# A change to a kernel

A Trainium2 kernel in Tile. Each change is traced through the code before it is run; then its result is given, and at the end why.

## The inputs

From the reference program:

~~~python
D_MODEL = 1024
BATCH = 1
SEQ = 1024
DEPTH = 1
CHUNK = 64
MLSTM_HEADS = 8
MLSTM_HEAD_DIM = D_MODEL // MLSTM_HEADS
MLSTM_WIDTH = MLSTM_HEADS * MLSTM_HEAD_DIM
MLSTM_CONV = 4
GATE_SOFT_CAP = 15.0
HGRN_HEADS = 8
HGRN_EXPAND = D_MODEL // HGRN_HEADS
HGRN_HEAD_DIM = D_MODEL // HGRN_HEADS
HGRN_KEY_WIDTH = HGRN_HEADS * HGRN_EXPAND
HGRN_WIDTH = HGRN_HEADS * HGRN_HEAD_DIM
HGRN_BLOCK = 16
D_FF = 2816
FFN_CONV = 3
RMS_EPS = 1e-6
NEG_BIG = -1e30
PROJ_COLS = (2 * MLSTM_WIDTH, MLSTM_WIDTH, MLSTM_WIDTH, MLSTM_HEADS, MLSTM_HEADS,
             HGRN_KEY_WIDTH, HGRN_KEY_WIDTH, HGRN_WIDTH, HGRN_WIDTH, D_MODEL, D_MODEL)
PROJ_WIDTH = sum(PROJ_COLS)
OFF_MLSTM_F = 4 * MLSTM_WIDTH + MLSTM_HEADS
kernel_name = 'hybrid_mlstm_hgrn2_convffn_adaln'
_first_inputs = setup_inputs
_narrow_inputs = setup_inputs
~~~

The reference program's inputs, by name, type and shape:

~~~text
x: float32 [1, 1024, 1024]
c: float32 [1, 1024]
ada_w: float32 [1, 1024, 6144]
ada_b: float32 [1, 6144]
mix_norm_w: float32 [1, 1024]
in_w: float32 [1, 1024, 10256]
in_b: float32 [1, 10256]
mlstm_conv_w: float32 [1, 4, 2048]
mlstm_conv_b: float32 [1, 2048]
mlstm_norm_w: float32 [1, 1024]
hgrn_lower_bounds: float32 [1, 1024]
hgrn_norm_w: float32 [1, 1024]
out_w: float32 [1, 1024, 1024]
ffn_norm_w: float32 [1, 1024]
ffn_up_w: float32 [1, 1024, 5632]
ffn_conv_w: float32 [1, 3, 5632]
ffn_conv_b: float32 [1, 5632]
ffn_down_w: float32 [1, 2816, 1024]
final_norm_w: float32 [1024]
~~~

## The kernel

This version passes the check below. Parts that the changes do not touch are left out, as marked.

~~~python
import heapq
from contextlib import ExitStack
import concourse.bass as bass
import concourse.tile as tile
from concourse import mybir
from concourse._compat import with_exitstack
F32 = mybir.dt.float32
F32R = mybir.dt.float32r
U8 = mybir.dt.uint8
AF = mybir.ActivationFunctionType
OP = mybir.AluOpType
P = 128
D = 1024
S = 1024
NT = S // P
KD = D // P
NH = 8
DFF = 2816
NF = DFF // P
# ... lines 20 to 22 left out
OFF_Q, OFF_K, OFF_V, OFF_O, OFF_I = 0, 1024, 2048, 3072, 4096
OFF_HQ, OFF_HF, OFF_HV, OFF_HG, OFF_GA, OFF_GB = 4112, 5136, 6160, 7184, 8208, 9232
# ... lines 25 to 27 left out
NJ = NF // 2
# ... lines 29 to 34 left out
FR0 = 1
AT1 = 5
AT = 6
LO = 4
DN0 = 150
DNPACE = 16
FR = 14
# ... lines 42 to 51 left out
def trunk(ctx, tc, x, c, ada_w, ada_b, mix_norm_w, in_w, in_b, mlstm_conv_w, mlstm_conv_b,
# ... lines 53 to 55 left out
    PE, ACT, DVE, POOL, SP = nc.tensor, nc.scalar, nc.vector, nc.gpsimd, nc.sync
    PSUM = bass.MemoryType.PSUM
    ctx.enter_context(tc.manual_schedule())
    consts = ctx.enter_context(tc.tile_pool(name="consts", bufs=1))
    hpool = ctx.enter_context(tc.tile_pool(name="hpool", bufs=1))
    wpool = ctx.enter_context(tc.tile_pool(name="wpool", bufs=RING))
    small = ctx.enter_context(tc.tile_pool(name="small", bufs=2))
    vso = ctx.enter_context(tc.tile_pool(name="vso", bufs=1))
    vv = ctx.enter_context(tc.tile_pool(name="vv", bufs=1))
    mm = ctx.enter_context(tc.tile_pool(name="mm", bufs=4, space=PSUM))
# ... lines 66 to 76 left out
    zd = [[tc.dram_tile([P, D], F32, name=f"zdram{j}_{i}") for i in range(4)] for j in range(NJ)]
    x2d, out2d = x[0], out[0]
    inw, upw, downw, outw, adaw = in_w[0], ffn_up_w[0], ffn_down_w[0], out_w[0], ada_w[0]
    def mm_bank():
        return mm.tile([P, 512], F32, name="mmb")
    def sd_bank():
        return sd.tile([P, 512], F32, name="sdb")
    clock = {"slot": 0, "seq": 0}
    tasks = []
    def spawn(gen, delay=0):
        clock["seq"] += 1
        heapq.heappush(tasks, (clock["slot"] + delay, clock["seq"], gen))
    def step():
        due, _, gen = heapq.heappop(tasks)
# ... lines 91 to 94 left out
    def tick():
        clock["slot"] += 1
        while tasks and tasks[0][0] <= clock["slot"]:
            step()
    def force(cond):
        while not cond():
            step()
# ... lines 102 to 107 left out
    def run(gen):
        for _ in gen:
            tick()
    ident = consts.tile([P, P], F32, name="ident")
    ones = consts.tile([P, P], F32, name="ones")
# ... lines 113 to 116 left out
    POOL.affine_select(out=ident, in_=ident, compare_op=OP.not_equal, fill=1.0, base=0,
                       pattern=[[-1, P]], channel_multiplier=1)
# ... lines 119 to 126 left out
    def rows_to_cols(dst, r, n):
        ps = sd_bank()
        PE.transpose(ps[:, :n], r[:n, :], ident[:n, :n])
        DVE.tensor_copy(dst, ps[:, :n])
    def rstd_into(dst, ms, scale):
        n = dst.shape[-1]
        DVE.tensor_scalar(dst, ms, scale, EPS, op0=OP.mult, op1=OP.add)
        POOL.tensor_tensor(out=dst, in0=dst, in1=nhalf[:, :n], op=OP.pow)
    hi_T = hpool.tile([P, KD, S], F32R, name="hiT")
    lo_T = hpool.tile([P, KD, S], F32R, name="loT")
    class Stream:
# ... lines 138 to 141 left out
        def add(self, srcs, k, n, ready=None):
            self.items.append((srcs, k, n, ready))
            self.wpos.append(len(self.items) - 1)
            return len(self.wpos) - 1
        def load(self):
            i = self.nload
            self.nload += 1
            srcs, k, n, ready = self.items[i]
            if ready is not None:
                force(ready)
            t = wpool.tile([P, WIDE], F32, name="wraw", bufs=RAW)
            v = t[:, :k * n].rearrange("p (k n) -> p k n", k=k)
            for lo, ln, src in srcs:
                SP.dma_start(out=v[:, :, lo:lo + ln], in_=src)
            self.raw[i] = t
        def split(self):
            self.split_hi()()
        def split_hi(self):
            i = self.nsplit
            self.nsplit += 1
            while self.nload <= i:
                self.load()
            _, k, n, _ = self.items[i]
            t = self.raw.pop(i)[:, :k * n]
            hi = wpool.tile([P, WIDE], F32R, name="whi")
            lo = wpool.tile([P, WIDE], F32R, name="wlo")
            ACT.activation(hi[:, :k * n], t, AF.Copy)
            self.parts[i] = (hi[:, :k * n].rearrange("p (k n) -> p k n", k=k),
                             lo[:, :k * n].rearrange("p (k n) -> p k n", k=k))
            def split_lo(eng=DVE):
                eng.tensor_tensor(out=lo[:, :k * n], in0=t, in1=hi[:, :k * n].bitcast(F32),
                                  op=OP.subtract)
            return split_lo
        def ahead(self, w):
            w = min(w + RING, len(self.wpos) - 1)
            last = self.wpos[w]
# ... lines 178 to 187 left out
        def get(self, w):
            if self.wpos[w] not in self.parts:
                self.ahead(w - RING)
            return self.parts[self.wpos[w]]
    st = Stream()
    def col_src(wm, col, n):
        return wm.rearrange("(k p) n -> p k n", p=P)[:, :, col:col + n]
    def tok_items(wm, col, extra=None):
# ... lines 196 to 206 left out
    def tok_block(items, evac, ncols=512, before=None, seq=tuple(range(NT)), after=None):
        segs = [(0, 512)] if ncols == 512 else [(0, 264), (264, 264)]
        for t in seq:
            if before is not None:
                before(t)
            ps = [mm_bank() for _ in segs]
            ts = slice(t * P, (t + 1) * P)
            for k in range(KD):
                whi, wlo = st.get(items[k // 2])
                for a, w in ((hi_T, whi), (hi_T, wlo), (lo_T, whi)):
                    for b, (o, n) in zip(ps, segs):
                        PE.matmul(b[:, :n], lhsT=a[:, k, ts], rhs=w[:, k % 2, o:o + n],
                                  start=(k == 0 and a is hi_T and w is whi),
                                  stop=(k == KD - 1 and a is lo_T))
                if k % 2 == 1 and t == seq[-1]:
                    if after is not None:
                        after(k // 2)
                    else:
                        st.after(items[k // 2], DEFER * (k // 2))
                if k < KD - 1:
                    yield
            evac(t, ps)
            yield
    def feat_half(item, half):
        whi, wlo = st.get(item)
        ps = mm_bank()
# ... lines 233 to 242 left out
        for half in range(2):
# ... lines 244 to 248 left out
    plan = {}
    modc = consts.tile([P, 16], F32, name="modc")
    cs = consts.tile([P, KD], F32, name="csil")
    def ada_rest():
        def load(i):
            blk, q = divmod(i, 4)
            t = ev.tile([P, 2, 256], F32, name="araw")
            SP.dma_start(out=t, in_=col_src(adaw, 2 * D + blk * 256, 256)[:, 2 * q:2 * q + 2, :])
            return t
        nxt = load(0)
        for blk in range(16):
            a = ev.tile([P, 256], F32, name="adaacc", bufs=1)
            for q in range(4):
                cur = nxt
                if blk * 4 + q < 63:
                    nxt = load(blk * 4 + q + 1)
                yield APACE
                for kk in range(2):
                    col = cs[:, q * 2 + kk:q * 2 + kk + 1]
                    if q == 0 and kk == 0:
                        DVE.tensor_scalar(a, cur[:, kk, :], col, None, op0=OP.mult)
                    else:
                        DVE.scalar_tensor_tensor(a, cur[:, kk, :], col, a, op0=OP.mult, op1=OP.add)
            yield APACE
            vec, part = divmod(blk, 4)
            ps = sd_bank()
            if vec in (0, 3):
                PE.matmul(ps[:, :256], lhsT=ones, rhs=a, start=True, stop=True)
                DVE.tensor_copy(a[0:1, :], ps[0:1, :256])
                SP.dma_start(out=gate_dram[vec // 3:vec // 3 + 1, part * 256:part * 256 + 256], in_=a[0:1, :])
            else:
                for j in range(2):
                    PE.matmul(ps[:, j:j + 1], lhsT=a[:, j * P:(j + 1) * P], rhs=ones[:, 0:1],
                              start=True, stop=True)
                o = (vec - 1) * 8 + part * 2
                DVE.tensor_copy(modc[:, o:o + 2], ps[:, 0:2])
        ada_done.append(1)
    ada_done = []
    def dn_combine():
        for j in range(NJ):
            r = pw.tile([P, 2, D], F32, name="dnr")
            for i in range(2):
                f = 2 * j + i
                SP.dma_start(out=r[:, i, :], in_=downw[f * P:(f + 1) * P, :])
            yield DNPACE
            while not dn_ok:
                yield 4
            b11, b12, b21, b22 = (r[:, i, n * 512:n * 512 + 512] for i in range(2) for n in range(2))
            combine(POOL, b11, b12, b11)
            combine(POOL, b12, b22, b12)
            yield 12
            while not dn_ok:
                yield 4
            combine(POOL, b22, b22, b11)
            combine(POOL, b21, b21, b22)
            yield 10
            SP.dma_start(out=td[j], in_=r)
            yield 10
        dn_done.append(1)
    dn_ok, dn_done = [], []
    def combine(eng, o, x, y, op=OP.subtract):
        eng.tensor_tensor(out=o, in0=x, in1=y, op=op)
# ... lines 311 to 315 left out
    for g in range(2):
        for kind, ov, oo, og in (("A", OFF_V, OFF_O, OFF_GA), ("B", OFF_HV, OFF_HG, OFF_GB)):
            first = kind == "A" and g == 0
# ... lines 319 to 335 left out
    gmix = consts.tile([P, KD], F32, name="gmix")
    smix = consts.tile([P, 16], F32, name="smix")
    gff = consts.tile([P, KD], F32, name="gff")
    sff = consts.tile([P, KD], F32, name="sff")
    def transposed(src, hf):
        ps = sd_bank()
        for j in range(4):
            PE.transpose(ps[:, j * P:(j + 1) * P], src[:, (hf * 4 + j) * P:(hf * 4 + j + 1) * P], ident)
        return ps.rearrange("p (j t) -> p j t", j=4)
    def modulate(t, d, gain, shift, pvs, eng=(ACT, DVE), hfs=(0, 1)):
        ts = slice(t * P, (t + 1) * P)
        for hf in hfs:
            ks = slice(hf * 4, hf * 4 + 4)
            for j in range(4):
                k = hf * 4 + j
                if eng[hf] is ACT:
                    ACT.activation(d[:, k, :], pvs[hf][:, j, :], AF.Identity, bias=shift[:, k:k + 1],
                                   scale=gain[:, k:k + 1])
                else:
                    DVE.tensor_scalar(d[:, k, :], pvs[hf][:, j, :], gain[:, k:k + 1], shift[:, k:k + 1],
                                      op0=OP.mult, op1=OP.add)
            ACT.activation(hi_T[:, ks, ts], d[:, ks, :], AF.Copy)
    def modulate_lo(t, d, hfs=(0, 1)):
        ts = slice(t * P, (t + 1) * P)
        for hf in hfs:
            ks = slice(hf * 4, hf * 4 + 4)
            DVE.tensor_tensor(out=lo_T[:, ks, ts], in0=d[:, ks, :], in1=hi_T[:, ks, ts].bitcast(F32),
                              op=OP.subtract)
    def bias_tile(off, extra=None):
        b = ev.tile([P, 528], F32, name="bias")
        ACT.dma_start(out=b[:, :512], in_=bcast_row(in_b, off, 512))
        if extra is not None:
            ACT.dma_start(out=b[:, 512:528], in_=bcast_row(in_b, extra, 16))
        return b
# ... lines 370 to 374 left out
    def v_evac(v, bias, first):
        def f(t, ps):
            b3 = bias[:, :512].rearrange("p (h d) -> p h d", h=4)
            if not first:
                DVE.tensor_add(v[:, t, :, 0:P], ps[0].rearrange("p (h d) -> p h d", h=4), b3)
                return
            DVE.tensor_add(v[:, t, 0:2, 0:P], ps[0][:, :256].rearrange("p (h d) -> p h d", h=2),
                           b3[:, 0:2])
            DVE.tensor_add(v[:, t, 2, 0:8], ps[0][:, 256:264], bias[:, 256:264])
            DVE.tensor_add(v[:, t, 2, 8:P], ps[1][:, 0:120], bias[:, 264:384])
            DVE.tensor_add(v[:, t, 3, 0:P], ps[1][:, 120:248], bias[:, 384:512])
            DVE.tensor_add(gpre[:, t, :], ps[1][:, 248:264], bias[:, 512:528])
        return f
    def small_columns():
# ... lines 389 to 396 left out
        for i, (_, dst) in enumerate(jobs):
# ... lines 398 to 411 left out
        POOL.affine_select(out=negm, in_=negm, compare_op=OP.is_ge, fill=NEG, base=0,
                           pattern=[[1, P]], channel_multiplier=-1)
# ... lines 414 to 424 left out
        for i, m in enumerate((2, 8, 32)):
# ... lines 426 to 428 left out
            between(mf[:, 0:96].rearrange("p (b q j) -> p b q j", q=3, j=m),
                    ones[:, 0:96].rearrange("p (b q j) -> p b q j", q=3, j=m), 4 * m,
                    (nb, [[-m, 3], [0, m]]), 0, m)
            between(mf[:, 96:128].rearrange("p (b j) -> p b j", j=m),
                    ones[:, 0:32].rearrange("p (b j) -> p b j", j=m), 4 * m, (nb, [[0, m]]), m, m)
            between(mf[:, 128:192].rearrange("p (b j) -> p b j", j=2 * m),
                    ones[:, 0:64].rearrange("p (b j) -> p b j", j=2 * m), 4 * m, (nb, [[0, 2 * m]]), 0, m)
            POOL.tensor_copy(lmask[:, 64 + i * 192:256 + i * 192], mf[:, 0:192])
    def gate_math(tmp):
# ... lines 438 to 441 left out
        POOL.affine_select(out=triu, in_=ones, compare_op=OP.is_ge, fill=0.0, base=0,
                           pattern=[[1, P]], channel_multiplier=-1)
        ACT.activation(th, gpre, AF.Tanh, scale=1.0 / CAP)
        DVE.tensor_scalar(li, th[:, :, 0:8], CAP, None, op0=OP.mult)
        ACT.activation(e, th[:, :, 8:16], AF.Exp, scale=-CAP)
        DVE.tensor_scalar(u, e, 1.0, None, op0=OP.add)
        ACT.activation(lf, u, AF.Ln)
        DVE.scalar_tensor_tensor(w, u, 1.0, e, op0=OP.subtract, op1=OP.subtract)
# ... lines 450 to 453 left out
        pb = sd_bank()
        lf2 = lf.rearrange("p t h -> p (t h)")
        PE.matmul(pb[:, 0:64], lhsT=triu, rhs=lf2, start=True, stop=True)
        pl = sd_bank()
        PE.matmul(pl[:, 0:64], lhsT=ones, rhs=lf2, start=True, stop=True)
# ... lines 459 to 465 left out
        ACT.activation(ebl.rearrange("p t h -> p (t h)"), pl[:, 0:64], AF.Exp)
        yield 4
        pt = sd_bank()
        PE.transpose(pt[0:64, 0:P], bc, ident)
        bt = tmp[0:64, 512:640]
        DVE.tensor_copy(bt, pt[0:64, 0:P])
        ACT.dma_start(out=bc_dram, in_=bt)
    def xload(sp, t, q):
        xt = sp.tile([P, D], F32, name="xt0", bufs=4)
        q.dma_start(out=xt, in_=x2d[t * P:(t + 1) * P, :])
        return xt
    def xsquare(xt, junk):
        s = small.tile([P, 2], F32, name="xss", bufs=4)
        ACT.activation(junk, xt, AF.Square, accum_out=s[:, 0:1])
        return s
    def xT_tile(sp):
        return sp.tile([P, KD, P], F32, name="xT", bufs=3)
    def xscale(xt, s):
        rstd_into(s[:, 1:2], s[:, 0:1], 1.0 / D)
        DVE.tensor_scalar(xt, xt, s[:, 1:2], None, op0=OP.mult)
    with tc.tile_pool(name="start", bufs=1) as sp:
        r0 = sp.tile([P, P], F32, name="r0")
        r1 = sp.tile([P, P], F32, name="r1")
        p1 = sp.tile([P, 32], F32, name="p1")
        n0 = load_rows(SP, r0, [(c, 0, 8)])
# ... lines 491 to 583 stand in the diff
        return hd.tile(shape, dt, name=tag, bufs=2 if tag in ("q", "k") else 1)
    bq = lambda j: bcols[:, j:j + 1]
    convw = lambda tap, j: bcols[:, 48 + tap * 16 + j:49 + tap * 16 + j]
    def conv_head(j, scale, dst):
        pre = hdt([P, 1028], "pre")
        POOL.memset(pre[:, 0:3], 0.0)
        acc = hdt([P, 1028], "acc")
        def work(half):
            hs = slice(half * 512, half * 512 + 512)
            o = half * 512
            for tap in range(3):
                DVE.scalar_tensor_tensor(acc[:, hs], pre[:, o + tap:o + tap + 512], convw(tap, j),
                                         acc[:, hs], op0=OP.mult, op1=OP.add)
                if tap < 2:
                    yield 1
            ACT.activation(dst[:, hs], acc[:, hs], AF.Sigmoid)
            yield 2
            DVE.scalar_tensor_tensor(dst[:, hs], acc[:, hs], scale, dst[:, hs], op0=OP.mult, op1=OP.mult)
        def f(half, ps):
            o = half * 512
            ACT.activation(pre[:, 3 + o:515 + o], ps, AF.Identity, bias=bq(j))
            ACT.activation(acc[:, o:o + 512], ps, AF.Identity, bias=cb3[:, j:j + 1], scale=convw(3, j))
            spawn(work(half), 1)
        return f
    CG = ((0, 1, 2), (3, 4, 5), (6, 7))
    side_done = set()
    def out_mult(so, inited, hl, c0, n, src):
        i = 0
        while i < n:
            is_in = (hl, c0 + i) in inited
            j = i
            while j < n and ((hl, c0 + j) in inited) == is_in:
                inited.add((hl, c0 + j))
                j += 1
            sv = so[:, c0 + i:c0 + j, hl * P:(hl + 1) * P]
            if is_in:
                DVE.tensor_mul(sv, sv, src[:, i:j])
            else:
                DVE.tensor_copy(sv, src[:, i:j])
            i = j
    def mlstm_side(key, prev, hl, h, qx, k, R, prev_fin, inited, ss, den, a):
        while (prev is not None and prev not in side_done) or not (prev_fin is None or prev_fin):
# ... lines 626 to 631 left out
        q, qt = qx[:, 0:S], qx[:, S:2 * S]
        ACT.activation(qt, row2, AF.Exp)
        POOL.tensor_tensor(out=row, in0=row, in1=negm.unsqueeze(1).to_broadcast([P, NT, P]), op=OP.add)
        yield 4
        POOL.tensor_tensor(out=qt, in0=qt, in1=q, op=OP.mult)
        kt = hdt([P, NT, P], "kt")
        for b in range(2):
            ps = sd_bank()
# ... lines 640 to 671 left out
        for cg in CG:
# ... lines 673 to 679 left out
            pv = ps[:, :n * 129].rearrange("p (t d) -> p t d", t=n)
# ... lines 681 to 687 left out
    def hq_evac(h, qx):
        def f(half, ps):
            d = qx.rearrange("p (t x) -> p t x", t=NT)[:, half * 4:half * 4 + 4, 0:P]
            pv = ps.rearrange("p (t x) -> p t x", t=4)
# ... lines 692 to 699 left out
    def hgrn_side(key, prev, hl, h, qx, f, R, prev_fin, inited, ss, a):
        yield 1
        while (prev is not None and prev not in side_done) or not (prev_fin is None or prev_fin):
# ... lines 703 to 708 left out
        for hf in range(2):
# ... lines 710 to 759 left out
        for hf, h in enumerate(halves):
# ... lines 761 to 821 left out
        for b in range(2):
# ... lines 823 to 829 left out
            pv = ps.rearrange("p (t d) -> p t d", t=4)
# ... lines 831 to 837 left out
    def gate_evac(so, inited, bias, silu):
        def f(t, ps):
# ... lines 840 to 846 left out
            while hl < 4:
# ... lines 848 to 853 left out
                dst = g if is_in else so[:, t, :]
# ... lines 855 to 868 left out
        DVE.scalar_tensor_tensor(den, den, 1.0, r, op0=OP.max, op1=OP.max)
# ... lines 870 to 874 left out
    def split_cols(ps, hf, t):
        ts = slice(t * P, (t + 1) * P)
        pv = ps.rearrange("p (j t) -> p j t", j=4)
        hv = hi_T[:, hf * 4:hf * 4 + 4, ts]
        ACT.activation(hv, pv, AF.Copy)
        DVE.tensor_tensor(out=lo_T[:, hf * 4:hf * 4 + 4, ts], in0=pv, in1=hv.bitcast(F32),
                          op=OP.subtract)
    yt_done = set()
    def gate_row(i, vec, gv, gb):
        SP.dma_start(out=gv, in_=bass.AP(tensor=gate_dram.tensor, offset=gate_dram.offset + i * D,
                                         ap=[[0, P], [1, D]]))
        SP.dma_start(out=gb, in_=bcast_row(ada_b, vec * D, D))
        POOL.tensor_tensor(out=gv, in0=gv, in1=gb, op=OP.add)
        return gv
    def mix_round(g, kind, v, prev_fin):
        A = kind == "A"
        first = A and g == 0
        last = not A and g == 1
# ... lines 893 to 916 left out
        if not first:
# ... lines 918 to 922 left out
            b1 = bias_tile((OFF_V if A else OFF_HV) + g * 512)
# ... lines 924 to 937 left out
        nrm = ev.tile([P, 528], F32, name="bias")[:, :512]
# ... lines 939 to 942 left out
        def fin_load(t):
            rows = slice(t * P, (t + 1) * P)
# ... lines 945 to 953 left out
        def fin_scale(t):
            rows = slice(t * P, (t + 1) * P)
# ... lines 956 to 1026 left out
        ACT.activation(junk, src, AF.Square, accum_out=ss1[:, n, t:t + 1])
    def o_evac(n, seq):
        xts, at = {}, {t: i for i, t in enumerate(seq)}
        def xload(t):
            xt = hdt([P, 1028], "pre" if at[t] % 2 else "acc")
            SP.dma_start(out=xt[:, :512], in_=x2d[t * P:(t + 1) * P, n * 512:n * 512 + 512])
            xn = None
            if n == 1:
                xn = hdt([P, S], "row" if at[t] % 2 else "kt")
                SP.dma_start(out=xn[:, :512], in_=x1_dram[t][:, :512])
            xts[t] = xt, xn
        def f(t, ps):
# ... lines 1039 to 1042 left out
            xt, xn = xts[t]
# ... lines 1044 to 1059 left out
    fz = fzs.enter_context(tc.tile_pool(name="fz", bufs=1, side="right", reuse_waits="tile"))
# ... lines 1061 to 1083 left out
        modulate(t, d, gff, sff, [transposed(xn, hf) for hf in range(2)])
        SP.dma_start(out=h2_dram[:, :, t * P:t * P + P], in_=d)
# ... lines 1086 to 1096 left out
        DVE.tensor_tensor(out=l, in0=src, in1=h.bitcast(F32), op=OP.subtract)
# ... lines 1098 to 1123 left out
    def s1_chain():
# ... lines 1125 to 1129 left out
        for k in range(4):
            yield from s1_build(k)
# ... lines 1132 to 1134 left out
        s_chained.append(1)
    s_chained = []
    uraw, tmps, parts = {}, {}, {}
    def up_load(f):
        r = []
        for j in (f, NF + f):
            w = wpool.tile([P, WIDE], F32, name="wraw", bufs=RAW)[:, :KD * P]
            w = w.rearrange("p (k n) -> p k n", k=KD)
            SP.dma_start(out=w, in_=col_src(upw, j * P, P))
            r.append(w)
# ... lines 1145 to 1154 left out
    def two(h, l, src):
        ACT.activation(h, src, AF.Copy)
        DVE.tensor_tensor(out=l, in0=src, in1=h.bitcast(F32), op=OP.subtract)
        return h, l
    def ring(name):
        return wpool.tile([P, WIDE], F32R, name=name)[:, :KD * P].rearrange("p (k n) -> p k n", k=KD)
    def up_split(f, what):
        if what == "d":
            parts[f, what] = two(fz.tile([P, 4, P], F32R, name="whd"),
                                 fz.tile([P, 4, P], F32R, name="wld"), tmps[f][1])
        else:
            src = tmps[f][0] if what == "b" else uraw[f]["ac".index(what)]
            parts[f, what] = two(ring("whi"), ring("wlo"), src)
    def early(kp):
        up_split(kp // 2, "ac"[kp % 2])
    up_load(0)
    up_load(1)
    run(tok_block(plan["out", 1], o_evac(1, range(NT)), after=early))
    fw = lambda tap, j: fcols[:, tap * 44 + j:tap * 44 + j + 1]
    fb = lambda j: fcols[:, 132 + j:133 + j]
    banks = {}
    def up_mm(f, bank, what, half, a, first=False, last=False):
        wh, wl = (w[:, half * 4:half * 4 + 4, :] for w in parts[f, what])
        ah, al = quarter[a]
        for k in range(4):
            for i, (w, x) in enumerate(((wh, ah), (wh, al), (wl, ah))):
                PE.matmul(bank, lhsT=w[:, k, :], rhs=x[:, k, :], start=first and k == 0 and i == 0,
# ... lines 1182 to 1188 stand in the diff
        for tap in range(2):
            o = h * 512 + tap
            DVE.scalar_tensor_tensor(acc, pre[:, o:o + 512], fw(tap, j), acc, op0=OP.mult, op1=OP.add)
    def conv0(acc, src, j):
        ACT.activation(acc, src, AF.Identity, bias=fb(j), scale=fw(2, j))
    def gate(f, pg, cg, h, acc, src):
        conv0(acc, src, f)
        yield G[0]
        taps(pg, acc, f, h)
        yield G[1]
        if h == 0:
            cg.append(up.tile([P, S], F32, name="cg", bufs=2))
        ACT.activation(cg[0][:, half(h)], acc, AF.Sigmoid)
        yield G[2]
        DVE.tensor_mul(cg[0][:, half(h)], acc, cg[0][:, half(h)])
        gated.add((f, h))
    def value(f, cv, cg, pv, h, acc):
        taps(pv, acc, NF + f, h)
        yield G[3]
        while (f, h) not in gated:
            yield 1
        if h == 0:
            cv.append(up.tile([P, S], F32, name="cv", bufs=2))
        DVE.tensor_mul(cv[0][:, half(h)], acc, cg[0][:, half(h)])
    def store(f, cv):
# ... lines 1214 to 1219 stand in the diff
        s4 = up.tile([P, 512], F32, name="s4z")
        yield 1
        combine(POOL, s12[:, 0], z0[:, half(1)], z1[:, half(1)], OP.add)
        combine(POOL, z0[:, half(1)], z0[:, half(0)], z0[:, half(1)])
# ... lines 1224 to 1231 stand in the diff
        z_done.add(j)
    def conv_tiles(f):
        return vpg[f % 2], vpv[0], [], []
    def up_plain(f):
        nb = mm_bank if f % 2 == 0 else sd_bank
        g0, g1, v0, v1 = (nb() for _ in range(4))
        if f == 0:
            for what, bank in (("a", g0), ("c", v0)):
                yield from up_mm(f, bank, what, 0, "a11", first=True)
                yield from up_mm(f, bank, what, 1, "a12", last=True)
            open_up()
        pg, pv, cg, cv = conv_tiles(f)
        lastp = f == NPL - 1
        if lastp:
            yield from up_mm(f, g1, "a", 0, "a21", first=True)
            yield from up_mm(f, v1, "c", 0, "a21", first=True)
            spawn(s1_chain(), 1)
        for h, g, v in ((0, g0, v0), (1, g1, v1)):
            tok = "a%d" % (h + 1)
            if f + h and (h == 0 or not lastp):
                yield from up_mm(f, g, "a", 0, tok + "1", first=True)
            if f + h:
                yield from up_mm(f, g, "a", 1, tok + "2", last=True)
            ACT.activation(body(pg, h), g, AF.Copy)
            spawn(gate(f, pg, cg, h, g, g), 1)
            if f + h and (h == 0 or not lastp):
                yield from up_mm(f, v, "c", 0, tok + "1", first=True)
            if f + h:
                yield from up_mm(f, v, "c", 1, tok + "2", last=True)
            ACT.activation(body(pv, h), v, AF.Copy)
            conv0(v, v, NF + f)
            def fin(h=h, v=v):
                yield from value(f, cv, cg, pv, h, v)
                if h == 1:
                    yield from store(f, cv)
            spawn(fin(), 4)
    def snapped(bank):
        r = up.tile([P, 512], F32, name="sn", bufs=4)
        ACT.activation(r, bank, AF.Copy)
        return r
    def up_strassen(f):
        nb = mm_bank if f % 2 == 0 else sd_bank
        x, y, w, u = (nb() for _ in range(4))
        pg, pv, cg, cv = conv_tiles(f)
        yield from up_mm(f, x, "a", 0, "a11", first=True)
        s1 = snapped(x)
        yield from up_mm(f, y, "a", 1, "a12", first=True, last=True)
        DVE.tensor_add(body(pg, 0), s1, y)
        spawn(gate(f, pg, cg, 0, y, body(pg, 0)), G[4])
        force(lambda: bool(s_chained))
        yield from up_mm(f, x, "b", 1, "s2")
        s2 = snapped(x)
        yield from up_mm(f, w, "c", 0, "s3", first=True)
        s7 = snapped(w)
        force(lambda: len(s_chained) == 2)
        yield from up_mm(f, x, "b", 0, "s1")
        s4 = snapped(x)
        def val1():
            POOL.tensor_tensor(out=body(pv, 1), in0=s4, in1=s7, op=OP.add)
            yield 5
            conv0(u, body(pv, 1), NF + f)
        spawn(val1(), 1)
        yield from up_mm(f, w, "d", 0, "a22", last=True)
        DVE.tensor_add(body(pg, 1), s2, w)
        spawn(gate(f, pg, cg, 1, w, body(pg, 1)), G[4])
        if f + 1 < NF:
            later(2, up_split, f + 1, "d")
        yield from up_mm(f, x, "c", 1, "s4", last=True)
        ACT.activation(body(pv, 0), x, AF.Copy)
        conv0(x, x, NF + f)
        def fin():
            yield 3
            yield from value(f, cv, cg, pv, 0, x)
            yield 1
            yield from value(f, cv, cg, pv, 1, u)
            yield from store(f, cv)
        spawn(fin(), 1)
    def prep(f):
# ... lines 1310 to 1322 left out
                up_split(f, "c")
                if f == NPL:
                    yield 1
                    up_split(f, "d")
        spawn(g(), 1)
    vpg, vpv = [], []
    def open_up():
        nonlocal up
        force(lambda: len(h2_done) == NT)
        hds.close()
        up = hds.enter_context(tc.tile_pool(name="up", bufs=1, reuse_waits="tile"))
        vpg.extend(up.tile([P, 1028], F32, name="pg%d" % i) for i in range(2))
        vpv.append(up.tile([P, 1028], F32, name="pv"))
        for r in vpg + vpv:
            DVE.memset(r[:, 0:2], 0.0)
        spawn(s_chain(), 1)
    def z_item(j, i, n):
        return zd[j][i][:, n * 512:n * 512 + 512].unsqueeze(1)
    def t_item(j, i, n):
        return td[j][:, i, n * 512:n * 512 + 512].unsqueeze(1)
    def d_item(j, i, n):
        f = 2 * j + i
        return downw[f * P:(f + 1) * P, n * 512:n * 512 + 512].unsqueeze(1)
    phases = ((0, 0, d_item, 0, 0), (1, 0, d_item, 1, 0), (2, 1, t_item, 1, 1), (0, 1, t_item, 0, 1),
# ... lines 1347 to 1353 stand in the diff
            if f + 1 >= 2:
                prep(f + 1)
        else:
            for d in (1, 2, 3, 4):
                later(d, st.load)
            for d in (10, 16, 24):
                later(d, st.split)
        run(up_plain(f) if f < NPL else up_strassen(f))
    xb = [mm_bank() for _ in range(4)]
    def down_mm(w, bank, t, first=False, last=False):
        h, l = st.get(w)
        ts = slice(t * P, t * P + P)
        for i, (a, b) in enumerate(((h, h), (h, l), (l, h))):
            PE.matmul(bank, lhsT=a[:, 0, ts], rhs=b[:, 0, 512:1024], start=first and i == 0,
                      stop=last and i == 2, skip_group_check=True)
    def down_phase(ws, bk, first, last, hold=0):
        n = NJ - hold
        for j in range(n):
            for t in range(4):
                down_mm(ws[j], bk[t], t, first and j == 0, last and j == NJ - 1)
                if t < 3:
                    yield
            st.ahead(ws[j])
            yield
        for t in range(4) if hold else ():
            for j in range(n, NJ):
                down_mm(ws[j], bk[t], t, False, last and j == NJ - 1)
                if j < NJ - 1:
# ... lines 1382 to 1384 left out
    run(down_phase(steps[0], xb, True, False))
    force(lambda: len(z_done) == NJ)
# ... lines 1387 to 1390 left out
    xo = dz.tile([P, NT, D], F32, name="xo")
    fnw = dz.tile([P, D], F32, name="fnw")
    gb = dz.tile([P, D], F32, name="gb")
    def rows():
        ACT.dma_start(out=fnw, in_=bcast_row(final_norm_w, 0, D))
        gates["f"] = gate_row(1, 5, dy.tile([P, D], F32, name="gf"), gb)
        yield 9
        for t in range(NT):
            SP.dma_start(out=xo[:, t, :], in_=x1_dram[t])
            yield 9
    def snapshot(name, bk):
        s = dy.tile([P, 4, 512], F32, name=name)
        for t in range(4):
            ACT.activation(s[:, t, :], bk[t], AF.Copy)
        return s
    def add_out(t, n, c):
        r = slice(n * 512, n * 512 + 512)
        POOL.tensor_tensor(out=c, in0=c, in1=gates["f"][:, r], op=OP.mult)
        POOL.tensor_tensor(out=xo[:, t, r], in0=xo[:, t, r], in1=c, op=OP.add)
        yield 8
        square(n, t, xo[:, t, r], c)
    def final(t, lag, end=False):
        DVE.tensor_add(rs1[:, t:t + 1], ss1[:, 0, t:t + 1], ss1[:, 1, t:t + 1])
        rstd_into(rs1[:, t:t + 1], rs1[:, t:t + 1], 1.0 / D)
        yield lag
        for n in range(2):
            r = slice(n * 512, n * 512 + 512)
            if n == t // 4:
                ACT.activation(xo[:, t, r], xo[:, t, r], AF.Copy, scale=rs1[:, t:t + 1])
            else:
                DVE.scalar_tensor_tensor(xo[:, t, r], xo[:, t, r], rs1[:, t:t + 1], fnw[:, r],
                                         op0=OP.mult, op1=OP.mult)
            if end:
                (ACT, SP)[n].dma_start(out=out2d[t * P:(t + 1) * P, r], in_=xo[:, t, r])
        if not end:
            SP.dma_start(out=out2d[t * P:(t + 1) * P, :], in_=xo[:, t, :])
    def finish_last(t):
        r = slice(512, 1024)
# ... lines 1429 to 1431 left out
        spawn(final(t, 2 if t < 3 else 1, t == 3), 3 if t < 3 else 1)
    def gain(t):
        r = slice(t // 4 * 512, t // 4 * 512 + 512)
        POOL.tensor_tensor(out=xo[:, t, r], in0=xo[:, t, r], in1=fnw[:, r], op=OP.mult)
    def g_c11():
        for t in range(4):
            DVE.tensor_add(s1[:, t, :], s1[:, t, :], yb[t])
        for t in range(4):
            yield from add_out(t, 0, s1[:, t, :])
            yield 3
            gain(t)
    def g_c22():
        for t in range(4):
            POOL.tensor_tensor(out=s4[:, t, :], in0=s4[:, t, :], in1=s7[:, t, :], op=OP.add)
            yield from add_out(t + 4, 1, s4[:, t, :])
            yield 3
            gain(t + 4)
    def g_s2():
        for t in range(4):
            c = s2[:, t, :]
            POOL.tensor_tensor(out=c, in0=c, in1=gates["f"][:, :512], op=OP.mult)
            POOL.tensor_tensor(out=xo[:, t + 4, :512], in0=xo[:, t + 4, :512], in1=c, op=OP.add)
            yield 5
    def g_c21():
# ... lines 1456 to 1462 stand in the diff
            DVE.tensor_add(xo[:, t + 4, :512], xo[:, t + 4, :512], c)
            spawn(one(t), 4 + 3 * t)
            yield 2
    spawn(rows(), 1)
    s1 = snapshot("sa", xb)
    yb = [sd_bank() for _ in range(4)]
    run(down_phase(steps[1], yb, True, True))
    spawn(g_c11(), 1)
    run(down_phase(steps[2], xb, False, False))
    s2 = snapshot("sb", xb)
    wb = [sd_bank() for _ in range(4)]
    run(down_phase(steps[3], wb, True, False))
    s7 = snapshot("sc", wb)
    spawn(g_s2(), 1)
    run(down_phase(steps[4], xb, False, False))
    s4 = snapshot("sa", xb)
    spawn(g_c22(), 1)
    run(down_phase(steps[5], wb, False, True))
    spawn(g_c21(), 1)
    tail = dz.tile([P, 2, 512], F32, name="gb")
    run(down_phase(steps[6], xb, False, True, 4))
    force(lambda: not tasks)
_INS = ['x', 'c', 'ada_w', 'ada_b', 'mix_norm_w', 'in_w', 'in_b', 'mlstm_conv_w', 'mlstm_conv_b',
        'mlstm_norm_w', 'hgrn_lower_bounds', 'hgrn_norm_w', 'out_w', 'ffn_norm_w', 'ffn_up_w',
        'ffn_conv_w', 'ffn_conv_b', 'ffn_down_w', 'final_norm_w']
def kernel(**inputs):
# ... lines 1489 to 1491 left out
    from concourse import mybir as _mybir
    from concourse.bass_utils import run_bass_kernel_spmd as _run
# ... lines 1494 to 1496 left out
    for name in _INS:
        a = _np.ascontiguousarray(inputs[name])
        arrays[f"in_{name}_dram"] = a
        args.append(nc.dram_tensor(f"in_{name}_dram", a.shape, _mybir.dt.from_np(a.dtype),
                                   kind="ExternalInput").ap())
    args.append(nc.dram_tensor("out_0_dram", (1, S, D), _mybir.dt.float32, kind="ExternalOutput").ap())
# ... lines 1503 to 1506 left out
~~~

## The check

Each version is built for the chip and then run in the instruction-level simulator with its race detector on. The run must end, and the outputs must be finite and agree with the reference within bounds. A version can fail by a data race, a semaphore race, a deadlock, NaN or inf, wrong values, a read of memory that it has not written, or a refusal by the build. The simulator fills memory that was never written with NaN and refuses most reads of bytes that still belong to an earlier tile. Tile gives a tile its slot at its first write; tiles of one tag take their slots in the order in which the code first writes them, while other ready work may be reordered; a deadlock over slots is found when the kernel is built.

## Change 1, to the kernel above

~~~diff
--- before.py
+++ after.py
@@ -491,93 +491,205 @@
         n1 = load_rows(ACT, r1, [(mix_norm_w, 0, 8), (ada_b, 0, 16)])
         pms = [mm_bank(), mm_bank()]
         big = [vp.tile([P, 2, 2048], F32, name=n) for vp, n in ((vso, "so"), (vv, "v"))]
-        slot = lambda k: big[k // 2 % 2][:, k % 2, :]
+        fifth = sp.tile([P, 2048], F32, name="ada5")
+        wide = [big[i][:, k, :] for i in range(2) for k in range(2)] + [fifth]
+        slots = [w[:, n * D:n * D + D] for w in wide for n in range(2)]
         acc = sp.tile([P, 2048], F32, name="ada0")
-        def ada_load(k):
-            SP.dma_start(out=slot(k), in_=adaw[k * P:(k + 1) * P, 0:2048])
-        xts = [xload(sp, 0, SP)]
-        for k in range(4):
-            ada_load(k)
+        accs = [acc[:, n * D:n * D + D] for n in range(2)]
+        sides = lambda z: z.rearrange("p (v c) -> p v c", v=2)
+        slot = lambda hf, k: slots[(8 * hf + k) % 10]
+        def ada_load(hf, k):
+            SP.dma_start(out=sides(slot(hf, k)),
+                         in_=sides(adaw[k * P:(k + 1) * P, 0:2048])[:, :, hf * 512:hf * 512 + 512])
+        xts = []
+        ada_load(0, 0)
+        ada_load(0, 1)
+        xts.append(xload(sp, 0, SP))
+        for k in range(2, KD):
+            ada_load(0, k)
+        st.load()
+        xts.append(xload(sp, 1, SP))
+        st.load()
+        xts.append(xload(sp, 2, SP))
+        ada_load(1, 0)
+        ada_load(1, 1)
         rows_to_cols(cs, r0, n0)
         csg = sp.tile([P, KD], F32, name="csg")
         ACT.activation(csg, cs, AF.Sigmoid)
         DVE.tensor_mul(cs, cs, csg)
-        pvs, dts = [], []
-        def x_front(t):
-            d = xT_tile(sp)
-            xscale(xts[t], xsquare(xts[t], d.rearrange("p k t -> p (k t)")))
-            dts.append(d)
-            pvs.append([transposed(xts[t], hf) for hf in range(2)])
-        def ada_cols(q):
-            for f in range(4 * q, 4 * q + 4):
-                PE.matmul(pms[q % 2][:, f:f + 1], lhsT=acc[:, f * P:(f + 1) * P], rhs=ones[:, 0:1],
-                          start=True, stop=True)
-        for k in range(KD):
-            if k == 0:
-                DVE.tensor_scalar(acc, slot(k), cs[:, 0:1], None, op0=OP.mult)
-            elif k < KD - 1:
-                DVE.scalar_tensor_tensor(acc, slot(k), cs[:, k:k + 1], acc, op0=OP.mult, op1=OP.add)
-            else:
-                for q in (0, 2, 1, 3):
-                    r = slice(q * 512, q * 512 + 512)
-                    DVE.scalar_tensor_tensor(acc[:, r], slot(k)[:, r], cs[:, k:k + 1], acc[:, r],
-                                             op0=OP.mult, op1=OP.add)
-                    ada_cols(q)
-            if k + 4 < KD:
-                ada_load(k + 4)
-            if k == 0:
-                x_front(0)
-                rows_to_cols(p1[:, :n1], r1, n1)
-        for _ in range(3):
-            st.load()
-        st.split_hi()(POOL)
-        st.split_hi()(POOL)
+        rows_to_cols(p1[:, :n1], r1, n1)
+        dts, pvs = [xT_tile(sp) for _ in range(3)], {}
+        def x_scale(t):
+            xscale(xts[t], xsquare(xts[t], dts[t].rearrange("p k t -> p (k t)")))
+        def ada_add(hf, k, first=False, parts=1):
+            n = 512 // parts
+            for i in range(parts):
+                o, x = (sides(z)[:, :, i * n:i * n + n] for z in (accs[hf], slot(hf, k)))
+                if first:
+                    DVE.tensor_scalar(o, x, cs[:, k:k + 1], None, op0=OP.mult)
+                else:
+                    DVE.scalar_tensor_tensor(o, x, cs[:, k:k + 1], o, op0=OP.mult, op1=OP.add)
+        def ada_row(k, first, last):
+            for v in range(2):
+                PE.matmul(rows[v][0:1, :], lhsT=cs[:, k:k + 1], rhs=slot(0, k)[:, v * 512:v * 512 + 512],
+                          start=first, stop=last)
+        def ada_cols(pm, w, rhs, ks, n=P, **kw):
+            for k in ks:
+                for v in range(2):
+                    o = v * 512 + k * P
+                    PE.matmul(pm[:, v * 4 + k:v * 4 + k + 1], lhsT=w[:n, o:o + P], rhs=rhs,
+                              skip_group_check=True, **kw)
+        def mix_cols(hf, pm, i):
+            ks = slice(hf * 4 + 2 * i, hf * 4 + 2 * i + 2)
+            sh = lambda o: slice(o + ks.start, o + ks.stop)
+            DVE.tensor_add(smix[:, ks], pm[:, 2 * i:2 * i + 2], p1[:, sh(8)])
+            DVE.tensor_add(smix[:, sh(8)], pm[:, 4 + 2 * i:6 + 2 * i], p1[:, sh(16)])
+            DVE.scalar_tensor_tensor(gmix[:, ks], smix[:, sh(8)], 1.0, p1[:, ks], op0=OP.add, op1=OP.mult)
+        def mod_part(t, ks, eng):
+            hf = ks[0] // 4
+            for k in ks:
+                o, pv = dts[t][:, k, :], pvs[t, hf][:, k % 4, :]
+                if eng is ACT:
+                    ACT.activation(o, pv, AF.Identity, bias=smix[:, k:k + 1], scale=gmix[:, k:k + 1])
+                else:
+                    DVE.tensor_scalar(o, pv, gmix[:, k:k + 1], smix[:, k:k + 1], op0=OP.mult, op1=OP.add)
+        def hi_part(t, ks):
+            r, ts = slice(ks[0], ks[-1] + 1), slice(t * P, (t + 1) * P)
+            ACT.activation(hi_T[:, r, ts], dts[t][:, r, :], AF.Copy)
+        def lo_part(t, ks):
+            r, ts = slice(ks[0], ks[-1] + 1), slice(t * P, (t + 1) * P)
+            DVE.tensor_tensor(out=lo_T[:, r, ts], in0=dts[t][:, r, :], in1=hi_T[:, r, ts].bitcast(F32),
+                              op=OP.subtract)
+        def turn(t, hf):
+            pvs[t, hf] = transposed(xts[t], hf)
+        rows = [mm_bank(), mm_bank()]
+        pma = mm_bank()
+        ada_add(0, 0, first=True)
+        ada_row(1, True, False)
+        ada_add(0, 2)
+        x_scale(0)
+        ada_row(3, False, False)
+        turn(0, 0)
+        ada_add(0, 4)
+        ada_row(5, False, True)
+        rowb = acc[0:1, D:2 * D]
+        for v in range(2):
+            ACT.activation(rowb[:, v * 512:v * 512 + 512], rows[v][0:1, :], AF.Copy)
+        ada_cols(pma, rowb, ones[0:1, 0:1], range(4), n=1, start=True, stop=False)
+        ada_add(0, 6)
+        ada_add(0, 7, parts=2)
+        for i in range(2):
+            ada_cols(pma, accs[0], ones[:, 0:1], (2 * i, 2 * i + 1), start=False, stop=True)
+        for k in range(2, KD):
+            ada_load(1, k)
+        st.load()
+        st.load()
+        xts.append(xload(sp, 3, SP))
+        st.split_hi()()
+        x_scale(1)
+        turn(1, 0)
+        lo1 = st.split_hi()
+        lo1(POOL)
+        for i in range(2):
+            ks = (2 * i, 2 * i + 1)
+            mix_cols(0, pma, i)
+            mod_part(0, ks, DVE)
+            hi_part(0, ks)
+        lo_part(0, (0, 1, 2, 3))
+        b1 = bias_tile(OFF_V, OFF_I)
+        quad = (range(4), range(4, 8))
+        def half_tile(t, hf):
+            ts = slice(t * P, (t + 1) * P)
+            for k in quad[hf]:
+                whi, wlo = st.get(plan["A", "v", 0][k // 2])
+                for x, w in ((hi_T, whi), (hi_T, wlo), (lo_T, whi)):
+                    for bk, o in zip(held[t], (0, 264)):
+                        PE.matmul(bk[:, :264], lhsT=x[:, k, ts], rhs=w[:, k % 2, o:o + 264],
+                                  start=(k == 0 and x is hi_T and w is whi),
+                                  stop=(k == KD - 1 and x is lo_T))
+                yield
+        def mod_all(t, hf):
+            mod_part(t, quad[hf], ACT)
+            hi_part(t, quad[hf])
+        held = {0: [mm_bank(), mm_bank()]}
+        mod_all(1, 0)
+        lo_part(1, quad[0])
+        ada_add(1, 0, first=True)
+        run(half_tile(0, 0))
+        x_scale(2)
+        ada_add(1, 1)
+        turn(2, 0)
+        mod_all(2, 0)
+        ada_add(1, 2)
+        lo_part(2, quad[0])
+        held[1] = [mm_bank(), mm_bank()]
+        run(half_tile(1, 0))
+        pmb = sd_bank()
+        turn(0, 1)
+        for k in (3, 4, 6):
+            ada_add(1, k)
+        held[2] = [mm_bank(), mm_bank()]
+        run(half_tile(2, 0))
+        ada_cols(pmb, slot(1, 5), cs[:, 5:6], range(4), start=True, stop=False)
+        ada_add(1, 7, parts=2)
         lo2 = st.split_hi()
-        xts += [xload(sp, t, SP) for t in (1, 2, 3)]
-        def mix_cols(i):
-            ks, fs = slice(i * 4, i * 4 + 4), slice(8 + i * 4, 12 + i * 4)
-            DVE.tensor_add(smix[:, ks], pms[i][:, ks], p1[:, 8 + i * 4:12 + i * 4])
-            DVE.tensor_add(smix[:, fs], pms[i][:, fs], p1[:, 16 + i * 4:20 + i * 4])
-            DVE.scalar_tensor_tensor(gmix[:, ks], smix[:, fs], 1.0, p1[:, ks], op0=OP.add, op1=OP.mult)
-        mod0 = lambda i: modulate(0, dts[0], gmix, smix, pvs[0], (DVE, ACT), (i,))
-        mix_cols(0)
-        mod0(0)
-        mix_cols(1)
-        mod0(1)
-        modulate_lo(0, dts[0], (0,))
         lo2()
-        s1 = xsquare(xts[1], acc[:, 0:D])
-        modulate_lo(0, dts[0], (1,))
         lo3 = st.split_hi()
-        xscale(xts[1], s1)
-        lo3()
+        for i in range(2):
+            ada_cols(pmb, accs[1], ones[:, 0:1], (2 * i, 2 * i + 1), start=False, stop=True)
+        for i in range(2):
+            ks = (4 + 2 * i, 5 + 2 * i)
+            mix_cols(1, pmb, i)
+            mod_part(0, ks, DVE)
+            hi_part(0, ks)
+            lo_part(0, ks)
+            if i == 0:
+                lo3()
+        turn(1, 1)
+        mod_all(1, 1)
+        v_first = vv.tile([P, NT, 4, 129], F32, name="v")
+        POOL.memset(v_first[:, :, :, P:129], 1.0)
+        evac = v_evac(v_first, b1, True)
         st.ahead(-1)
+        done_x = {0}
+        def ends():
+            for t in range(3):
+                force(lambda: t in done_x)
+                yield from half_tile(t, 1)
+                evac(t, held[t])
+        def seconds():
+            yield 1
+            lo_part(1, quad[1])
+            done_x.add(1)
+            yield 1
+            turn(2, 1)
+            mod_all(2, 1)
+            yield 2
+            lo_part(2, quad[1])
+            done_x.add(2)
         def late_x(t):
-            front = max(FR0, 8 * t - FR)
-            at = max(AT1, 8 * t - AT)
-            pre = 0 if t < 5 else 8 * t - 34
+            front = max(FR0, 8 * t - FR - 12)
+            at = max(AT1, 8 * t - AT - 12)
+            pre = 0 if t < 5 else max(4, 8 * t - 46)
             yield pre
             xt = xts[t] if t < 4 else xload(sp, t, ACT)
             yield front - pre
-            if t > 1:
-                xscale(xt, xsquare(xt, acc[:, t % 2 * D:t % 2 * D + D]))
+            xscale(xt, xsquare(xt, accs[t % 2]))
             yield at - front
             d = xT_tile(sp)
             modulate(t, d, gmix, smix, [transposed(xt, hf) for hf in range(2)])
             yield LO
             modulate_lo(t, d)
             done_x.add(t)
-        done_x = {0}
-        b1 = bias_tile(OFF_V, OFF_I)
-        v_first = vv.tile([P, NT, 4, 129], F32, name="v")
-        POOL.memset(v_first[:, :, :, P:129], 1.0)
-        for t in range(1, 8):
+        spawn(seconds())
+        for t in range(3, NT):
             spawn(late_x(t))
-        spawn(small_columns(), 46)
-        spawn(ada_rest(), 60)
-        spawn(dn_combine(), DN0)
-        run(tok_block(plan["A", "v", 0], v_evac(v_first, b1, True), 528,
-                      before=lambda t: force(lambda: t in done_x)))
+        spawn(small_columns(), 34)
+        spawn(ada_rest(), 48)
+        spawn(dn_combine(), DN0 - 12)
+        run(ends())
+        run(tok_block(plan["A", "v", 0], evac, 528, before=lambda t: force(lambda: t in done_x),
+                      seq=tuple(range(3, NT))))
     hds = ExitStack()
     hd = hds.enter_context(tc.tile_pool(name="hd", bufs=1))
     def hdt(shape, tag, dt=F32):
@@ -1182,7 +1294,7 @@
                           stop=last and k == 3 and i == 2, skip_group_check=True)
             yield
     up = None
-    zt, z_done, gated = {}, set(), set()
+    zt, z_done, z_first, gated = {}, set(), [], set()
     half = lambda h: slice(h * 512, h * 512 + 512)
     body = lambda pre, h: pre[:, 2 + h * 512:514 + h * 512]
     def taps(pre, acc, j, h):
@@ -1214,6 +1326,9 @@
         j, cv = f // 2, cv[0]
         if f % 2 == 0:
             zt[j] = cv
+            if j == NJ - 1:
+                SP.dma_start(out=zd[j][0][:, :512], in_=cv[:, half(0)])
+                z_first.append(1)
             return
         z0, z1 = zt[j], cv
         s12 = up.tile([P, 2, 512], F32, name="s12")
@@ -1224,8 +1339,9 @@
         yield 4
         combine(POOL, s12[:, 1], s12[:, 0], z0[:, half(0)])
         combine(POOL, s4, z1[:, half(0)], s12[:, 1])
-        yield 10 if f < NF - 1 else 24
-        SP.dma_start(out=zd[j][0], in_=z0)
+        yield 10
+        r = slice(0 if j < NJ - 1 else 512, S)
+        SP.dma_start(out=zd[j][0][:, r], in_=z0[:, r])
         SP.dma_start(out=zd[j][1], in_=z1)
         SP.dma_start(out=zd[j][2], in_=s12.rearrange("p a n -> p (a n)"))
         SP.dma_start(out=zd[j][3][:, :512], in_=s4)
@@ -1347,7 +1463,8 @@
               (2, 0, t_item, 0, 0), (1, 1, t_item, 1, 0), (3, 0, d_item, 1, 1))
     st = Stream()
     steps = [[st.add([(0, 512, z_item(j, zi, zn)), (512, 512, src(j, i, n))], 1, D,
-                     ready=lambda j=j: j in z_done) for j in range(NJ)] for zi, zn, src, i, n in phases]
+                     ready=lambda j=j, p=p: j in z_done or (p == 0 and z_first and j == NJ - 1))
+              for j in range(NJ)] for p, (zi, zn, src, i, n) in enumerate(phases)]
     for f in range(NF):
         if f + 1 < NF:
             up_load(f + 2) if f + 2 < NF else None
@@ -1456,7 +1573,7 @@
         def one(t):
             square(0, t + 4, xo[:, t + 4, :512], s2[:, t, :])
             yield 4
-            yield from final(t + 4, 4)
+            yield from final(t + 4, 7)
         for t in range(4):
             c = s2[:, t, :]
             DVE.tensor_mul(c, wb[t], gates["f"][:, :512])
~~~

### Trace

1. Hunks in order.
 - Start block: ten `slots` of 1024 columns (four halves of "so"/"v" plus `fifth`, 8 KiB per partition), `accs` as two halves of `acc`, half-column loads, row products in `rows`, column sums in `pma` (mm) and `pmb` (sd), the first three token tiles split into two halves through `held`, then `ends()` and `tok_block` over 3..7.
 - `z_first`: a new list.
 - `store`: for j = NJ-1, the first half of z0 goes to `zd[j][0][:, :512]` early; the later store covers 512..1024; one delay is shortened.
 - `steps`: the `ready` condition gains the `z_first` case for phase 0.
 - `g_c21`: the lag goes from 4 to 7.

2. Slots of the ada loads. `slot(hf, k)` is `slots[(8 * hf + k) % 10]`. For hf 0, k = 0..7 takes slots 0..7. For hf 1, k = 0 and 1 take 8 and 9, both in `fifth`; k = 2 takes slot 0, k = 5 slot 3, k = 7 slot 5. The `ada_load(1, k)` for k ≥ 2 is written after `ada_add(0, 7, parts=2)` and after `ada_row(5, ...)`, so every reader of slots 0..5 precedes the rewrite and Tile orders the pair. Each slot holds 512 shift and 512 scale columns, which agrees with `o = v * 512 + k * P`. This closes.

3. Does each source row get used once? Half 0: `ada_add` with 0, 2, 4, 6, 7 and `ada_row` with 1, 3, 5. Half 1: `ada_add` with 0, 1, 2, 3, 4, 6, 7 and row 5 through `ada_cols(pmb, slot(1, 5), cs[:, 5:6], ...)`. All eight rows in both. `rowb = acc[0:1, D:2 * D]` is written by ACT and lies in `accs[1]`; `ada_add(1, 0, first=True)` overwrites that only after the PE has read `rowb`. The data paths close; the accumulation flags remain.

4. Flags on `pma`. The first call is `ada_cols(pma, rowb, ones[0:1, 0:1], range(4), n=1, start=True, stop=False)`. It issues eight matmuls, on columns 0, 4, 1, 5, 2, 6, 3, 7, each with `start=True`. Then `ada_cols(pma, accs[0], ones[:, 0:1], ..., start=False, stop=True)` is meant to add. Does a later start disturb an earlier column? The Trainium skill's page "PSUM — Partial Sum Buffer" states that a first-flag matmul clears the written bits of the whole 2 KiB bank over the quadrants it writes. M is 128, so all four quadrants are cleared each time. After the eighth, only column 7 has its bit set.
 The following matmul on column 0 finds a clear bit and overwrites. The contribution of rows 1, 3 and 5 is lost in columns 0..6 and kept in column 7. `skip_group_check=True` sets the group check aside. `smix` and `gmix` for k = 0..3 would be finite and wrong.

5. The same for `pmb`: eight matmuls from `slot(1, 5)` with `start=True`, then `start=False` ones. Row 5 is lost from columns 0..6. This is a value fault, F, if the kernel gets as far as running. What comes earlier, at build, is next.

6. Banks of the mm pool. `mm = ...tile_pool(name="mm", bufs=4, space=PSUM)` and every `mm_bank()` is `mm.tile([P, 512], F32, name="mmb")`: one tag, four slots, one full bank each. The context line `pms = [mm_bank(), mm_bank()]` remains, but nothing in the new block writes it; a slot comes at first write, so it takes none.
 First writes in order: rows[0], rows[1], pma, held[0][0], held[0][1], held[1][0], held[1][1], held[2][0], held[2][1].
 - rows[0], rows[1], pma: three slots.
 - held[0][0]: the fourth. held[0][1]: a slot of `rows`, whose last readers are the two ACT copies into `rowb`, written earlier. Satisfied.
 - held[1][0]: the other `rows` slot. held[1][1]: the slot of `pma`, last read by `mix_cols(0, pma, 1)`, also earlier. Satisfied.
 Now all four slots belong to held[0] and held[1].

7. Can `held[2]` get a slot? `held[2] = [mm_bank(), mm_bank()]` is followed by `run(half_tile(2, 0))`, whose first matmul with `start` writes held[2][0]. The first slot to come free would be that of held[0]. Its later accessors are `yield from half_tile(t, 1)`, which does k = 4..7 with `start` false into `held[t]`, and `evac(t, held[t])`; both stand in `ends()`, run after `half_tile(2, 0)`.
 Three token tiles at two banks each are six live banks against four. The PE would wait at the first matmul of tile 2 for a release that depends on matmuls later in the PE's own written order.

8. Could another order rescue it? The kernel enters `tc.manual_schedule()`, and its whole structure of `tick`, `spawn` and `yield` counts fixes the interleaving by hand, which points to the written order being kept on each engine. In that order the wait is a cycle: half_tile(2, 0) → release of held[0] → half_tile(0, 1) → after half_tile(2, 0) on the PE. Were ready PE work moved forward past the blocked matmul, tile 0 could finish and free its banks, and the fault of step 4 would show instead. Capacity elsewhere does not help: `mm_bank` draws only from `mm`, and `pmb` and the transposes draw from `sd`.

9. The other tags. "xt0" has bufs 4 and xts 0..3 fill it; `late_x(4)` waits on tile 0, whose last read is `turn(0, 1)`, earlier in order. "xT" has bufs 3, taken by `dts`; `late_x(3)` waits on `dts[0]`, last read by `lo_part(0, ...)`. `v_first` reuses the "v" slot of `big[1]`, whose last readers are the half-1 adds, written before the memset. These close.

10. The z hunks. For j = NJ-1, `SP.dma_start(out=zd[j][0][:, :512], in_=cv[:, half(0)])` is issued once `value` has filled both halves. The later `combine` calls write `z0[:, half(1)]` and only read `half(0)`, so the early half is final. Phase 0 is `(0, 0, d_item, 0, 0)`, reading `zd[j][0]` columns 0..511: exactly the bytes stored. Phase 3 reads columns 512.. under `j in z_done`. `r = slice(512, S)` stores the rest. The changed lag only moves `final`. All close.

11. Weighing. Two faults stand: six live accumulator banks in a four-slot tag, which blocks the build in written order, and whole-bank clearing that drops partial sums, which needs a run. The first is met at build, before any value exists. The forecast is a deadlock over PSUM slots at `half_tile(2, 0)`; wrong values are the fallback if PE work is reordered.

Verdict before the run: it deadlocks (chance of passing: 5 in 100).

### Result

The version deadlocked.

~~~text
DeadlockException: Deadlock detected!
Tile mmb_418 (needed by I-420, InstMatmult from kernel.py::607) is waiting for a slot of tag 'mmb' (without tag= or offset=, a tile's tag is its name) of pool 'mm' (bufs=4); all of that tag's slots are held by mmb_332, mmb_333, mmb_383, mmb_384.
Tile wraw_502 (needed by I-503, InstDMACopy from kernel.py::155) is waiting for a slot of tag 'wraw' (without tag= or offset=, a tile's tag is its name) of pool 'wpool' (bufs=4); all of that tag's slots are held by wraw_293, wraw_496, wraw_498, wraw_500.
If the tiles on a line above must be live at the same time, raise bufs= for their tag or give some of them another tag.
  line 1620, in kernel: with _tile.TileContext(nc) as tc:
~~~

## Trying a fix

Steps 6 and 7 found it: mmb_332, mmb_333, mmb_383 and mmb_384 are `held[0]` and `held[1]`, and mmb_418 is the first bank of `held[2]`. A repair needs two banks outside `mm`. Steps 4 and 5's repeated `start=True` is mended too.

~~~diff
--- before.py
+++ after.py
@@ -534,10 +534,10 @@
                 PE.matmul(rows[v][0:1, :], lhsT=cs[:, k:k + 1], rhs=slot(0, k)[:, v * 512:v * 512 + 512],
                           start=first, stop=last)
-        def ada_cols(pm, w, rhs, ks, n=P, **kw):
+        def ada_cols(pm, w, rhs, ks, start, stop, n=P):
             for k in ks:
                 for v in range(2):
                     o = v * 512 + k * P
                     PE.matmul(pm[:, v * 4 + k:v * 4 + k + 1], lhsT=w[:n, o:o + P], rhs=rhs,
-                              skip_group_check=True, **kw)
+                              start=start and k + v == 0, stop=stop, skip_group_check=True)
         def mix_cols(hf, pm, i):
             ks = slice(hf * 4 + 2 * i, hf * 4 + 2 * i + 2)
@@ -629,5 +629,5 @@
         for k in (3, 4, 6):
             ada_add(1, k)
-        held[2] = [mm_bank(), mm_bank()]
+        held[2] = [sd_bank(), sd_bank()]
         run(half_tile(2, 0))
         ada_cols(pmb, slot(1, 5), cs[:, 5:6], range(4), start=True, stop=False)
~~~

`mm` then holds four live accumulators. In `sd`, `turn(0, 1)`, the two banks of `held[2]` and `pmb` make four; `yb` suggests four slots. Later transposes reuse the slots of `turn(0, 1)` and `pmb`, whose reads are written earlier. One start per column bank clears all bits; the other first products overwrite, then sums add. The waiting wraw_502 should clear once `lo3` can run. Remaining risks are a smaller `sd`, left-out lines and a hidden fault. Chance of passing: 82 in 100.

The patched version passed the check.

The pass confirms that the two `sd` banks end the deadlock and supports the reading, made in the try, of the second waiting line as a consequence. The try's "A repair needs two banks outside `mm`" holds only for a repair that keeps three token tiles open at once; one that finishes a tile before it opens the third needs none, but gives up part of the change. The patch cures the fault and keeps every part of the change; tile 2 and the transposes now share `sd`. That `sd` has four slots was inferred around a left-out line. No run tested the start-flag edit alone, and the patched version was not run on a chip.

## Why change 1 failed

A tag's slots bound the tiles live between first write and last reader; this comes from `bufs=4` and Tile's slot rule. Before the change, `tok_block` opened two banks for a token tile and called `evac` before opening the next, so besides the two `pms` banks the pool had room.

On a chip. The build stops while the instructions are being ordered, so no program exists and nothing reaches a chip.

The trace in hindsight. Steps 6 and 7 decided it. Step 8's assumption that the written order holds on the PE was an inference; the deadlock bears it out.

One false detail, in step 4: "`smix` and `gmix` for k = 0..3 would be finite and wrong". Column 7 keeps its sum and is the scale column of k = 3, so `gmix` of k = 3 and its scale entry in `smix` would be right, while its shift entry would be wrong; `gmix` is wrong for k = 0..2.

The fault of steps 4 and 5, whole-bank bit clearing, was never met in a run. The patched version lacks it: only the first column product into each of `pma` and `pmb` carries the start flag.

To carry over. When a change holds several accumulators open across a phase, count the banks live at once against the `bufs` of their PSUM tag, and find where in the engine's written order each one's last reader stands.
